# A change to a kernel

A Trainium2 kernel in Tile for eight cores. Each change is traced through the code before it is run; then its result is given, and at the end why.

## The inputs

From the reference program:

~~~python
D_MODEL = 1024
BATCH = 1
SEQ = 512
DEPTH = 2
GRID_W = 64
CTX_LEN = 256
N_MIXERS = 2
N_HEADS = 16
HEAD_DIM = D_MODEL // N_HEADS
D_FF = 2816
CONV_WIDTH = 31
WIN_R = 8
WIN_C = 16
N_MOD = 9
N_CONV_LAYERS = (DEPTH + 1) // 2
N_NA_LAYERS = DEPTH // 2
RMS_EPS = 1e-6
LN_EPS = 1e-5
MASK_VALUE = -1e30
kernel_name = 'hybrid_conformer_natten_dit_trunk'
_drawn_inputs = setup_float32
def setup_float32(seed: int = 0) -> dict:
    key = jax.random.key(0)
    ks = iter(jax.random.split(key, 32))
    def nrm(shape, scale):
        return jax.random.normal(next(ks), shape, jnp.float32) * scale
    D, F = D_MODEL, D_FF
    return {
        'x': nrm((BATCH, SEQ, D), 1.0),
        'c': nrm((BATCH, D), 1.0),
        'ctx': nrm((BATCH, CTX_LEN, D), 1.0),
        'c_ctx': nrm((D,), 1.0),
        'mod_w': nrm((DEPTH, D, N_MOD * D), 0.5 * D ** -0.5),
        'mod_b': nrm((DEPTH, N_MOD * D), 0.02),
        'norm_g': 1.0 + nrm((DEPTH, 3, D), 0.05),
        'ffn_w_gate': nrm((DEPTH, 2, D, F), D ** -0.5),
        'ffn_w_up': nrm((DEPTH, 2, D, F), D ** -0.5),
        'ffn_w_down': nrm((DEPTH, 2, F, D), F ** -0.5),
        'conv_w_pw1': nrm((N_CONV_LAYERS, D, 2 * D), D ** -0.5),
        'conv_b_pw1': nrm((N_CONV_LAYERS, 2 * D), 0.02),
        'conv_w_dw': nrm((N_CONV_LAYERS, CONV_WIDTH, D), CONV_WIDTH ** -0.5),
        'conv_b_dw': nrm((N_CONV_LAYERS, D), 0.02),
        'conv_ln_g': 1.0 + nrm((N_CONV_LAYERS, D), 0.05),
        'conv_ln_b': nrm((N_CONV_LAYERS, D), 0.02),
        'conv_w_pw2': nrm((N_CONV_LAYERS, D, D), D ** -0.5),
        'conv_b_pw2': nrm((N_CONV_LAYERS, D), 0.02),
        'na_w_qkv': nrm((N_NA_LAYERS, D, 3 * D), D ** -0.5),
        'na_b_qkv': nrm((N_NA_LAYERS, 3 * D), 0.02),
        'na_rpb': nrm((N_NA_LAYERS, N_HEADS, 2 * WIN_R - 1, 2 * WIN_C - 1), 0.1),
        'na_w_o': nrm((N_NA_LAYERS, D, D), D ** -0.5),
        'na_b_o': nrm((N_NA_LAYERS, D), 0.02),
        'final_g': 1.0 + nrm((D,), 0.05),
    }
def setup_float32(seed=0):
    import zlib
    import numpy as np
    out = dict(_drawn_inputs(seed))
    spreads = {}
    factors = {'norm_g': 3.039,
     'conv_b_pw1': 8.0,
     'conv_b_dw': 7.992,
     'conv_ln_g': 5.219,
     'conv_ln_b': 8.0,
     'conv_b_pw2': 8.0,
     'na_b_qkv': 8.0,
     'na_rpb': 8.0,
     'na_b_o': 8.0}
    for name, (base, spread) in spreads.items():
        noise = np.random.default_rng([zlib.crc32(name.encode()), seed]).standard_normal(out[name].shape)
        drawn = base * np.exp(spread * noise) if base else spread * noise
        out[name] = jnp.asarray(drawn.astype(out[name].dtype))
    for name, factor in factors.items():
        out[name] = (out[name] * factor).astype(out[name].dtype)
    return out
def setup_inputs():
    return {k: jnp.asarray(v).astype(jnp.bfloat16) for k, v in setup_float32(0).items()}
~~~

## The kernel

This version passes the check below.

~~~python
from collections import deque
from contextlib import ExitStack
import numpy as np
import ml_dtypes
from concourse import mybir
import concourse.bass as bass
BF = mybir.dt.bfloat16
F32 = mybir.dt.float32
U16 = mybir.dt.uint16
ACT = mybir.ActivationFunctionType
OP = mybir.AluOpType
AX = mybir.AxisListType
GROUPS = [list(range(8))]
RMS_EPS = 1e-6
LN_EPS = 1e-5
MASK_VALUE = -1e30
D = 1024
NT = 256
MSG = 264
FT = ((0, 128), (128, 128), (256, 96))
TAPS = 31
def input_shard_spec():
    a = ("core_a", "core_b", "hbm")
    return {
        "x": (None, None, a), "ctx": (None, None, a),
        "norm_g": (None, None, a),
        "ffn_w_gate": (None, None, None, a), "ffn_w_up": (None, None, None, a),
        "ffn_w_down": (None, None, a, None),
        "conv_w_dw": (None, None, a), "conv_b_dw": (None, a), "conv_ln_g": (None, a),
        "conv_ln_b": (None, a), "conv_w_pw2": (None, None, a), "conv_b_pw2": (None, a),
        "na_rpb": (None, a, None, None), "na_w_o": (None, None, a), "na_b_o": (None, a),
        "final_g": (a,),
    }
def _mask():
    out = np.zeros((128, 3, 8, 32), np.float32)
    for v, n in enumerate((0, 1, 3)):
        start = min(max(n * 16 - 8, 0), 32)
        for c in range(16):
            q0 = min(max(n * 16 + c - 8, 0), 48)
            kc = start + np.arange(32)
            row = np.where((kc >= q0) & (kc < q0 + 16), 0.0, MASK_VALUE)
            for r in range(8):
                out[127 - (16 * r + c), v] = row[None, :]
    return out.astype(ml_dtypes.bfloat16)
def kernel(tc, ins, outs):
    nc = tc.nc
    out = outs[0]
    ident_np = np.eye(128, dtype=np.float32).astype(ml_dtypes.bfloat16)
    const_np = np.concatenate([ident_np, ident_np[::-1]], axis=1)
    const_d = nc.inline_tensor(const_np, name="const_ident")
    mask_d = nc.inline_tensor(_mask().reshape(128, 768), name="const_mask")
    E = mybir.EngineType
    with ExitStack() as st:
        cpool = st.enter_context(tc.sbuf_pool(name="cpool", bufs=1))
        wpool = st.enter_context(tc.sbuf_pool(name="wpool", bufs=2))
        mpool = st.enter_context(tc.sbuf_pool(name="mpool", bufs=3))
        tpool = st.enter_context(tc.sbuf_pool(name="tpool", bufs=3))
        xpool = st.enter_context(tc.sbuf_pool(name="xpool", bufs=2))
        ppool = st.enter_context(tc.psum_pool(name="ppool", bufs=4))
        dpool = st.enter_context(tc.psum_pool(name="dpool", bufs=2))
        spool = st.enter_context(tc.psum_pool(name="spool", bufs=2))
        st.enter_context(tc.manual_schedule(engines={E.PE, E.Pool, E.SP, E.DVE, E.Activation}))
        load = nc.sync.dma_start
        xtok = cpool.tile([128, 6, 128], BF, name="xtok")
        load(out=xtok[:, 4:6, :], in_=ins["ctx"][0].rearrange("(t p) c -> p t c", p=128))
        load(out=xtok[:, 0:4, :], in_=ins["x"][0].rearrange("(t p) c -> p t c", p=128))
        pid = nc.sync.partition_id()
        crow = cpool.tile([16, 128], BF, name="crow")
        vrow = cpool.tile([24, 128], BF, name="vrow")
        lrow = cpool.tile([42, 128], BF, name="lrow")
        const = cpool.tile([128, 256], BF, name="const")
        vload = nc.scalar.dma_start
        vload(out=crow[0:8, :], in_=ins["c"][0].rearrange("(k c) -> k c", c=128))
        vload(out=crow[8:16, :], in_=ins["c_ctx"].rearrange("(k c) -> k c", c=128))
        vload(out=const[:], in_=const_d[:, :])
        vload(out=vrow[18:24, :], in_=ins["norm_g"].rearrange("i j c -> (i j) c"))
        pida = nc.scalar.partition_id()
        vload(out=vrow[0:18, :], in_=ins["mod_b"].rearrange("i (n c) -> (i n) c", c=D)[:, bass.ds(pida * 128, 128)])
        ident, flip = const[:, 0:128], const[:, 128:256]
        mod_w = ins["mod_w"].rearrange("i (k p) (n c) -> i n p k c", p=128, c=D)
        modw, ffw = {}, {}
        mine = lambda ap: ap[:, :, bass.ds(pid * 128, 128)]
        def load_mod(i, n):
            modw[i, n] = mpool.tile([128, 8, 128], BF, name=f"modw_{i}_{n}", tag="modw", bufs=6)
            return load(out=modw[i, n][:], in_=mine(mod_w[i, n]))
        def load_ffn(i, j):
            def part(which, h):
                if (i, j) not in ffw:
                    ffw[i, j] = (wpool.tile([128, 8, 352], BF, name=f"wg{i}{j}", tag="wg"),
                                 wpool.tile([128, 8, 352], BF, name=f"wu{i}{j}", tag="wu"),
                                 wpool.tile([128, 3, D], BF, name=f"wd{i}{j}", tag="wd"))
                t = ffw[i, j][which]
                if which < 2:
                    v = ins["ffn_w_up" if which else "ffn_w_gate"][i, j].rearrange("(k p) f -> p k f", p=128)
                    return load(out=t[:, 4 * h:4 * h + 4, :], in_=v[:, 4 * h:4 * h + 4, :])
                v = ins["ffn_w_down"][i, j]
                if h == 0:
                    return load(out=t[:, 0:2, :], in_=v[0:256, :].rearrange("(k p) c -> p k c", p=128))
                return load(out=t[0:96, 2, :], in_=v[256:352, :])
            return [lambda w=w, h=h: part(w, h) for w in range(3) for h in range(2)]
        load_mod(0, 1)
        load_mod(0, 0)
        def load_late():
            load(out=lrow[0:2, :], in_=ins["conv_b_pw1"][0].rearrange("(s c) -> s c", c=D)[:, bass.ds(pid * 128, 128)])
            for row, nm in ((2, "conv_b_dw"), (3, "conv_ln_g"), (4, "conv_ln_b"), (5, "conv_b_pw2"), (9, "na_b_o")):
                load(out=lrow[row:row + 1, :], in_=ins[nm][:, :])
            load(out=lrow[6:9, :], in_=ins["na_b_qkv"][0].rearrange("(s c) -> s c", c=D)[:, bass.ds(pid * 128, 128)])
            load(out=lrow[10:11, :], in_=ins["final_g"].rearrange("(o c) -> o c", o=1))
            load(out=lrow[11:42, :], in_=ins["conv_w_dw"][0])
        wpw1 = cpool.tile([128, 8, 2, 128], BF, name="wpw1")
        wpw2 = cpool.tile([128, 8, 128], BF, name="wpw2")
        wqkv = cpool.tile([128, 8, 3, 128], BF, name="wqkv")
        wo = cpool.tile([128, 8, 128], BF, name="wo")
        rp = cpool.tile([2, 512], BF, name="rp")
        mask = cpool.tile([128, 3, 256], BF, name="mask")
        wide = cpool.tile([128, 2, 8, 48], BF, name="wide")
        rpd = nc.dram_tensor("rpd", [2, 512], BF)
        nc.vector.memset(rp[:], 0.0)
        def load_cols(dst, src, s):
            return load(out=dst[:, :, s, :], in_=mine(src.rearrange("(k p) (s c) -> s p k c", p=128, c=D)[s]))
        def load_wide(h):
            for r in range(8):
                d = load(out=wide[16 * r:16 * r + 16, h, :, :], in_=bass.AP(rpd, h * 512 + 31 * r, [[1, 16], [31, 8], [1, 48]]))
            return d
        rows = lambda ap: ap.rearrange("(k p) c -> p k c", p=128)
        first = load_ffn(0, 0)
        queue = deque(
            [lambda n=n: load_mod(0, n) for n in (2, 3, 4)]
            + [lambda s=s: load_cols(wpw1, ins["conv_w_pw1"][0], s) for s in range(2)]
            + [lambda: load_mod(0, 5), lambda: load(out=wpw2[:], in_=rows(ins["conv_w_pw2"][0]))]
            + load_ffn(0, 1)
            + [lambda n=n: load_mod(0, n) for n in (6, 7)]
            + [lambda: load(out=rp[:, 16:481], in_=ins["na_rpb"][0].rearrange("h a b -> h (a b)")),
               lambda: load(out=rpd[:, :], in_=rp[:]),
               lambda: load_mod(0, 8), lambda: load_mod(1, 0), lambda: load_mod(1, 1),
               lambda: load(out=mask[:], in_=mask_d[:, :].rearrange("p (v f) -> p v f", v=3)),
               lambda: load_wide(0), lambda: load_wide(1)]
            + load_ffn(1, 0)
            + [lambda: load_mod(1, 2)]
            + [lambda s=s: load_cols(wqkv, ins["na_w_qkv"][0], s) for s in range(3)]
            + [lambda: load_mod(1, 3), lambda: load_mod(1, 4)]
            + [lambda: load(out=wo[:], in_=rows(ins["na_w_o"][0]))]
            + [lambda: load_mod(1, 5)]
            + load_ffn(1, 1)
            + [lambda n=n: load_mod(1, n) for n in (6, 7, 8)])
        order = mybir.DependencyInfo(mybir.DependencyClass.Sync, mybir.DependencyReason.DATA)
        def pump(after, n=1):
            for _ in range(min(n, len(queue))):
                d = queue.popleft()()
                tc.add_manual_dep(d.ins, after.ins.name, order, reason="load pacing")
        for f in first[0:2]:
            f()
        ones = cpool.tile([128, 1], BF, name="ones")
        nc.vector.memset(ones[:], 1.0)
        mhalf = cpool.tile([128, 4], F32, name="mhalf")
        nc.vector.memset(mhalf[:], -0.5)
        vec = cpool.tile([128, 66], F32, name="vec")
        p = spool.tile([128, 512], BF, name="vps", tag="sm")
        nc.tensor.transpose(p[:, 0:16], crow[:], ident[0:16, 0:16])
        scf = cpool.tile([128, 16], F32, name="scf")
        sc = cpool.tile([128, 2, 16], BF, name="sc")
        nc.scalar.activation(scf[:], p[:, 0:16], ACT.Silu)
        nc.vector.tensor_copy(sc[:, 0, :], scf[:])
        nc.vector.tensor_tensor(sc[:, 1, :], scf[:], sc[:, 0, :], op=OP.subtract)
        scv = sc[:].rearrange("p s (v k) -> p k (s v)", v=2)
        vcol = lambda r: vec[:, r:r + 1]
        MB, NG = 0, 18
        BPW1, BDW, LNG, LNB, BPW2, BQKV, BO, FG, WDW = 24, 26, 27, 28, 29, 30, 33, 34, 35
        xr = cpool.tile([128, 768], F32, name="xr")
        def load_x(t0, n):
            p = spool.tile([128, 512], BF, name="xps", tag="sm")
            for t in range(n):
                nc.tensor.transpose(p[:, t * 128:(t + 1) * 128], xtok[:, t0 + t, :], ident)
            nc.vector.tensor_copy(xr[:, t0 * 128:(t0 + n) * 128], p[:, 0:n * 128])
        mod = cpool.tile([128, 2, 9, 2], F32, name="mod")
        gsc = cpool.tile([128, 2, 3, 2], F32, name="gsc")
        hgate = cpool.tile([128, 2, 3, 2], F32, name="hgate")
        def make_mod(i, n):
            ps = spool.tile([128, 512], F32, name="mps", tag="sm")
            for k in range(8):
                nc.tensor.matmul(ps[:, 0:4], modw[i, n][:, k, :], scv[:, k, :], start=(k == 0), stop=(k == 7))
            nc.vector.tensor_scalar(mod[:, i, n, :], ps[:, 0:2], vcol(MB + 9 * i + n), None, op0=OP.add)
            nc.vector.tensor_tensor(mod[:, i, n, :], mod[:, i, n, :], ps[:, 2:4], op=OP.add)
            j = n // 3
            if n % 3 == 1:
                nc.vector.tensor_scalar(gsc[:, i, j, :], mod[:, i, n, :], 1.0, vcol(NG + 3 * i + j), op0=OP.add, op1=OP.mult)
            if n % 3 == 2:
                nc.vector.tensor_scalar(hgate[:, i, j, :], mod[:, i, n, :], 0.5, None, op0=OP.mult)
        load_x(4, 2)
        load_x(0, 4)
        xl = xr[:, 0:512].rearrange("p (r c) -> p r c", c=64)
        VIEW = {"X1": xr[:, 0:256], "X2": xr[:, 256:512], "C": xr[:, 512:768],
                "L": xl[:, :, 0:32], "R": xl[:, :, 32:64]}
        LANE = {"X1": 0, "X2": 1, "C": 2, "L": 0, "R": 1}
        def like(ap, g):
            return ap.rearrange("p (r c) -> p r c", c=32) if g in "LR" else ap
        def exchange(g, dst, src, **pattern):
            with tc.collective(replica_groups=GROUPS, shared_outs=[dst], sems=1, stream=LANE[g]) as cc:
                inc = cc.remote_dma_broadcast_einops(dst, src, remote_sem=cc.sems[0], **pattern)
                cc.wait_inc(cc.sems[0], inc, acquire=[dst])
        def gather(g, dst, src):
            exchange(g, dst.bitcast(U16), src.bitcast(U16), repeat="R p f -> S p R f")
        def halves(vals, cols):
            hi = tpool.tile([128, 2 * cols], BF, name="hi")
            lo = tpool.tile([128, 2 * cols], BF, name="lo")
            nc.vector.tensor_copy(hi[:], vals[:])
            nc.vector.tensor_tensor(lo[:], vals[:], hi[:], op=OP.subtract)
            return hi, lo
        def spread(g, parts, cols, name):
            ps = spool.tile([128, 512], F32, name="bps", tag="sm")
            for t in range(2 * cols):
                for s, h in enumerate(parts):
                    nc.tensor.matmul(ps[:, t * 128:(t + 1) * 128], h[:, t:t + 1].to_broadcast([128, 128]), ident, start=(s == 0), stop=(s == 1))
            sb = xpool.tile([128, cols * NT], F32, name=name, tag=f"spread{cols}_{LANE[g]}", bufs=1)
            nc.scalar.copy(sb[:], ps[:, 0:cols * NT])
            return sb
        def power(name, in_):
            n = in_.shape[1]
            r = tpool.tile([128, n], F32, name=name)
            nc.gpsimd.tensor_tensor(r[:], in_, mhalf[:, 0:n], op=OP.pow)
            return r
        def squares(g):
            sq = tpool.tile([128, NT], BF, name="sq")
            nc.scalar.activation(like(sq[:], g), VIEW[g], ACT.Square)
            return sq
        def sums(sq, dst):
            ps = spool.tile([128, 512], F32, name="ssps", tag="sm")
            for t in range(2):
                nc.tensor.matmul(ps[:, t:t + 1], sq[:, t * 128:(t + 1) * 128], ones[:], start=True, stop=True)
            nc.vector.tensor_copy(dst, ps[:, 0:2])
        def rms_of(sums):
            ss = tpool.tile([128, 2], F32, name="ss")
            nc.vector.tensor_reduce(ss[:], sums.rearrange("p r t -> p t r"), axis=AX.X, op=OP.add)
            nc.vector.tensor_scalar(ss[:], ss[:], 1.0 / D, RMS_EPS, op0=OP.mult, op1=OP.add)
            return power("rstd", ss[:])
        msgs = {}
        def norm_squares(g, i, j):
            msg = xpool.tile([128, MSG], BF, name=f"msg_{g}{i}{j}", tag=f"msg{LANE[g]}")
            msgs[g] = (msg, squares(g), f"{g}{i}{j}")
        def norm_scale(g, i, j):
            v = 1 if g == "C" else 0
            msg = msgs[g][0]
            last = nc.vector.tensor_scalar(like(msg[:, 0:NT], g), VIEW[g], gsc[:, i, j, v:v + 1], None, op0=OP.mult)
            nc.vector.tensor_copy(msg[:, NT:NT + 1], mod[:, i, 3 * j, v:v + 1])
            nc.vector.memset(msg[:, NT + 1:NT + 2], 0.0)
            nc.vector.memset(msg[:, NT + 6:MSG], 0.0)
            return last
        def pre_norm(g, i, j):
            norm_squares(g, i, j)
            norm_scale(g, i, j)
        def norm_sums(g):
            msg, sq, name = msgs[g]
            sums(sq, msg[:, NT + 2:NT + 6].bitcast(F32))
        def norm_gather(g):
            msg, sq, name = msgs[g]
            ev[g] = xpool.tile([128, 8, MSG], BF, name=f"ev_{name}", tag=f"ev{LANE[g]}", bufs=1)
            gather(g, ev[g][:], msg[:])
        def post_norm(g):
            norm_sums(g)
            norm_gather(g)
        def recv_norm(g, ev):
            r = rms_of(ev[:, :, NT + 2:NT + 6].bitcast(F32))
            return halves(r, 1)
        class Ffn:
            def __init__(self, g, i, j):
                self.g, self.i, self.j = g, i, j
                self.P = {}
                self.hid = None
            def mm(self, n):
                m, w = divmod(n, 2)
                mo, mw = FT[m]
                e, wt = ev[self.g], ffw[self.i, self.j][w]
                P = ppool.tile([128, 512], F32, name="P", tag="big")
                for k in range(8):
                    last = nc.tensor.matmul(P[:mw, 0:NT + 1], wt[:, k, mo:mo + mw], e[:, k, 0:NT + 1], start=(k == 0), stop=(k == 7))
                pump(last)
                self.P[n] = P
            def post(self, n):
                m, w = divmod(n, 2)
                mw, P, g = FT[m][1], self.P[n], self.g
                if self.hid is None:
                    self.hid = xpool.tile([128, 3, NT], BF, name=f"hid_{g}{self.i}{self.j}", tag=f"hid{LANE[g]}", bufs=1)
                t = tpool.tile([128, NT], F32, name="t")
                nc.vector.tensor_tensor(t[:mw], P[:mw, 0:NT], rb[g][:mw], op=OP.mult)
                if w == 0:
                    b = tpool.tile([128, 1], F32, name="b")
                    nc.vector.tensor_copy(b[:mw], P[:mw, NT:NT + 1])
                    self.sg = tpool.tile([128, NT], F32, name="sg")
                    nc.scalar.activation(self.sg[:mw], t[:mw], ACT.Silu, bias=b[:mw])
                else:
                    nc.vector.scalar_tensor_tensor(self.hid[:mw, m, :], t[:mw], P[:mw, NT:NT + 1], self.sg[:mw], op0=OP.add, op1=OP.mult)
            def up(self, first=0, hooks={}):
                for n in range(first, 6):
                    self.mm(n)
                    self.post(n)
                    if n in hooks:
                        hooks[n]()
            def down(self, hook=lambda: None):
                ffn_down(self.g, self.i, self.j, self.hid, hook)
        def ffn_down(g, i, j, hid, hook=lambda: None):
            wd = ffw[i, j][2]
            snd = xpool.tile([128, 8, NT], BF, name=f"snd_{g}{i}{j}", tag=f"snd{LANE[g]}", bufs=1)
            pss = [dpool.tile([128, 2, NT], F32, name="dn", tag="dn") for q in range(2)]
            def mms(ps, q, s, ms):
                for m in ms:
                    mw = FT[m][1]
                    nc.tensor.matmul(ps[:, s, :], wd[:mw, m, (2 * q + s) * 128:(2 * q + s + 1) * 128], hid[:mw, m, :], start=(m == 0), stop=(m == 2))
            mms(pss[0], 0, 0, (0, 1))
            mms(pss[1], 1, 0, (0, 1))
            for q in range(4):
                if q < 2:
                    ps = pss[q]
                    mms(ps, q, 0, (2,))
                else:
                    ps = dpool.tile([128, 2, NT], F32, name="dn", tag="dn")
                    mms(ps, q, 0, (0, 1, 2))
                mms(ps, q, 1, (0, 1, 2))
                nc.scalar.copy(snd[:, 2 * q:2 * q + 2, :], ps[:])
                if q == 1:
                    hook()
            rcv[g] = xpool.tile([128, 8, NT], BF, name=f"rcv_{g}{i}{j}", tag=f"rcv{LANE[g]}", bufs=1)
            exchange(g, rcv[g][:], snd[:], rearrange="R p S f -> S p R f")
        ev, rb, rcv, part = {}, {}, {}, {}
        def ffn_add(g):
            a4 = tpool.tile([128, 4, NT], BF, name="a4", bufs=2)
            a2 = tpool.tile([128, 2, NT], F32, name="a2", bufs=2)
            nc.vector.tensor_tensor(a4[:], rcv[g][:, 0:4, :], rcv[g][:, 4:8, :], op=OP.add)
            nc.vector.tensor_tensor(a2[:], a4[:, 0:2, :], a4[:, 2:4, :], op=OP.add)
            part[g] = a2
        def ffn_end(g, i, j):
            v = 1 if g == "C" else 0
            a2 = part[g]
            a1 = tpool.tile([128, NT], F32, name="a1", bufs=2)
            nc.vector.tensor_tensor(a1[:], a2[:, 0, :], a2[:, 1, :], op=OP.add)
            nc.vector.scalar_tensor_tensor(VIEW[g], like(a1[:], g), hgate[:, i, 2 * j:2 * j + 1, v], VIEW[g], op0=OP.mult, op1=OP.add)
        def send(g, i, j):
            pre_norm(g, i, j)
            post_norm(g)
        def recv_a(g):
            part[g, "r"] = recv_norm(g, ev[g])
        def recv_b(g):
            rb[g] = spread(g, part[g, "r"], 1, f"rb_{g}")
        def recv(g):
            recv_a(g)
            recv_b(g)
        def after(i, j):
            return (i, 1) if j == 0 else (i + 1, 0)
        def stream(blocks, first, before, after_last, hooks={}):
            prev = before
            for b, cur in enumerate(blocks):
                nxt = blocks[b + 1] if b + 1 < len(blocks) else None
                hk = dict(hooks.get(b, {}))
                cur.up(first, hk)
                if nxt:
                    nxt.mm(0)
                    recv_a(nxt.g)
                if prev:
                    ffn_add(prev[0])
                    ffn_end(*prev)
                if nxt:
                    cur.down(lambda: recv_b(nxt.g))
                    if prev:
                        pre_norm(prev[0], *after(*prev[1:]))
                    nxt.post(0)
                    nxt.mm(1)
                    nxt.post(1)
                    if prev:
                        post_norm(prev[0])
                    prev, first = (cur.g, cur.i, cur.j), 2
                else:
                    after_last(cur)
        for g in ("C", "X1", "X2"):
            norm_squares(g, 0, 0)
            norm_sums(g)
        p = spool.tile([128, 512], BF, name="vps", tag="sm")
        nc.tensor.transpose(p[:, 0:24], vrow[:], ident[0:24, 0:24])
        nc.vector.tensor_copy(vec[:, 0:24], p[:, 0:24])
        make_mod(0, 1)
        make_mod(0, 0)
        last = norm_scale("C", 0, 0)
        norm_gather("C")
        for f in first[2:6]:
            d = f()
            tc.add_manual_dep(d.ins, last.ins.name, order, reason="load pacing")
        load_late()
        norm_scale("X1", 0, 0)
        norm_scale("X2", 0, 0)
        recv_a("C")
        def late_vectors():
            p = spool.tile([128, 512], BF, name="vps", tag="sm")
            nc.tensor.transpose(p[:, 0:42], lrow[:], ident[0:42, 0:42])
            nc.vector.tensor_copy(vec[:, 24:66], p[:, 0:42])
        diag = cpool.tile([128, TAPS, 128], BF, name="diag")
        def make_diag(a, b):
            for w in range(a, b):
                nc.vector.tensor_scalar(diag[:, w, :], ident, vcol(WDW + w), None, op0=OP.mult)
        mods = lambda i, *ns: [make_mod(i, n) for n in ns]
        c00 = Ffn("C", 0, 0)
        c00.mm(0)
        recv_b("C")
        c00.post(0)
        norm_gather("X1")
        c00.mm(1)
        c00.post(1)
        def last00(cur):
            recv_a("C")
            pw1_mm("C", 1)
            cur.down(lambda: recv_b("C"))
            pre_norm("X1", 0, 1)
        up = {"X": cpool.tile([128, 512 + 30], BF, name="upx"), "C": cpool.tile([128, 256 + 30], BF, name="upc")}
        for k, n in (("X", 512), ("C", 256)):
            nc.gpsimd.memset(up[k][:, 0:15], 0.0)
            nc.gpsimd.memset(up[k][:, 15 + n:30 + n], 0.0)
        UPOS = {"X1": ("X", 0), "X2": ("X", 256), "C": ("C", 0)}
        pw1p = {}
        def pw1_mm(g, s):
            P = ppool.tile([128, 512], F32, name="A", tag="big")
            for k in range(8):
                nc.tensor.matmul(P[:, 0:NT + 1], wpw1[:, k, s, :], ev[g][:, k, 0:NT + 1], start=(k == 0), stop=(k == 7))
            pw1p[g, s] = P
        def pw1_post(g):
            A, B = pw1p[g, 0], pw1p[g, 1]
            bt = tpool.tile([128, 2], F32, name="bt")
            tg = tpool.tile([128, NT], F32, name="tgf")
            th = tpool.tile([128, NT], BF, name="th")
            ta = tpool.tile([128, NT], F32, name="taf")
            a = tpool.tile([128, NT], BF, name="a")
            nc.vector.tensor_scalar(bt[:, 1:2], B[:, NT:NT + 1], vcol(BPW1 + 1), 0.5, op0=OP.add, op1=OP.mult)
            nc.vector.tensor_tensor(tg[:], B[:, 0:NT], rb[g][:], op=OP.mult)
            nc.scalar.activation(th[:], tg[:], ACT.Tanh, bias=bt[:, 1:2], scale=0.5)
            nc.vector.tensor_scalar(bt[:, 0:1], A[:, NT:NT + 1], vcol(BPW1), None, op0=OP.add)
            nc.vector.tensor_tensor(ta[:], A[:, 0:NT], rb[g][:], op=OP.mult)
            nc.vector.tensor_scalar(a[:], ta[:], bt[:, 0:1], 0.5, op0=OP.add, op1=OP.mult)
            k, o = UPOS[g]
            nc.vector.scalar_tensor_tensor(up[k][:, 15 + o:15 + o + NT], th[:], 1.0, a[:], op0=OP.add, op1=OP.mult)
        uc, sevs, evv = {}, {}, {}
        cps = {}
        def conv(g, a=0, b=TAPS, hooks={}):
            k, o = UPOS[g]
            if a == 0:
                cps[g] = dpool.tile([128, 2, NT], F32, name="dn", tag="dn")
            for w in range(a, b):
                last = nc.tensor.matmul(cps[g][:, 0, :], diag[:, w, :], up[k][:, o + w:o + w + NT], start=(w == 0), stop=(w == TAPS - 1))
                if w in hooks:
                    hooks[w]()
            pump(last)
        def conv_post(g):
            ps = cps[g]
            u = xpool.tile([128, NT], BF, name=f"uc_{g}", tag=f"uc{LANE[g]}", bufs=1)
            sq = tpool.tile([128, NT], BF, name="csq")
            nc.vector.tensor_scalar(u[:], ps[:, 0, :], vcol(BDW), None, op0=OP.add)
            nc.scalar.activation(sq[:], ps[:, 0, :], ACT.Square, bias=vcol(BDW))
            uc[g] = (u, sq)
        def conv_sums(g):
            sp = spool.tile([128, 512], F32, name="ssps", tag="sm")
            for s, src in enumerate(uc[g]):
                for t in range(2):
                    nc.tensor.matmul(sp[:, 2 * s + t:2 * s + t + 1], src[:, t * 128:(t + 1) * 128], ones[:], start=True, stop=True)
            smsg = xpool.tile([128, 8], BF, name=f"smsg_{g}", tag=f"smsg{LANE[g]}", bufs=1)
            nc.vector.tensor_copy(smsg[:].bitcast(F32), sp[:, 0:4])
            sev = xpool.tile([128, 8, 8], BF, name=f"sev_{g}", tag=f"sev{LANE[g]}", bufs=1)
            gather(g, sev[:], smsg[:])
            sevs[g] = sev
        def ln_a(g):
            sev = sevs[g]
            s4 = tpool.tile([128, 4], F32, name="s4")
            nc.vector.tensor_reduce(s4[:], sev[:].bitcast(F32).rearrange("p r t -> p t r"), axis=AX.X, op=OP.add)
            mv = tpool.tile([128, 4], F32, name="mv")
            nc.vector.tensor_scalar(mv[:], s4[:], 1.0 / D, None, op0=OP.mult)
            m2 = tpool.tile([128, 2], F32, name="m2")
            nc.vector.tensor_tensor(m2[:], mv[:, 0:2], mv[:, 0:2], op=OP.mult)
            var = tpool.tile([128, 2], F32, name="var")
            nc.vector.scalar_tensor_tensor(var[:], mv[:, 2:4], LN_EPS, m2[:], op0=OP.add, op1=OP.subtract)
            r = power("lrstd", var[:])
            rn = tpool.tile([128, 4], F32, name="rn")
            nc.vector.tensor_copy(rn[:, 0:2], r[:])
            nc.vector.scalar_tensor_tensor(rn[:, 2:4], mv[:, 0:2], -1.0, r[:], op0=OP.mult, op1=OP.mult)
            part[g, "ln"] = halves(rn, 2)
        def ln_b(g):
            sb = spread(g, part[g, "ln"], 2, f"lnb_{g}")
            v1 = tpool.tile([128, NT], F32, name="v1")
            nc.vector.tensor_tensor(v1[:], uc[g][0][:], sb[:, 0:NT], op=OP.mult)
            v2 = tpool.tile([128, NT], F32, name="v2")
            nc.vector.tensor_tensor(v2[:], v1[:], sb[:, NT:2 * NT], op=OP.add)
            vm = xpool.tile([128, NT], BF, name=f"vm_{g}", tag=f"vm{LANE[g]}", bufs=1)
            nc.scalar.activation(vm[:], v2[:], ACT.Silu, bias=vcol(LNB), scale=vcol(LNG))
            e = xpool.tile([128, 8, NT], BF, name=f"evv_{g}", tag=f"rcv{LANE[g]}", bufs=1)
            gather(g, e[:], vm[:])
            evv[g] = e
        def proj(g, i, w, b):
            v = 1 if g == "C" else 0
            ps = ppool.tile([128, 512], F32, name="P", tag="big")
            e = evv[g]
            for k in range(8):
                nc.tensor.matmul(ps[:, 0:NT], w[:, k, :], e[:, k, :], start=(k == 0), stop=(k == 7))
            tmp = tpool.tile([128, NT], F32, name="ptmp")
            nc.vector.tensor_scalar(tmp[:], ps[:, 0:NT], vcol(b), mod[:, i, 5, v:v + 1], op0=OP.add, op1=OP.mult)
            nc.vector.tensor_tensor(VIEW[g], like(tmp[:], g), VIEW[g], op=OP.add)
        def run(*fs):
            return lambda: [f() for f in fs]
        stream([c00, Ffn("X1", 0, 0), Ffn("X2", 0, 0)], 2, None, last00,
               {0: {2: lambda: norm_gather("X2")},
                1: {2: lambda: mods(0, 2, 3, 4), 4: late_vectors},
                2: {2: lambda: make_diag(0, 8), 3: lambda: make_diag(8, 16), 4: lambda: make_diag(16, 24), 5: lambda: make_diag(24, 31)}})
        pw1_mm("C", 0)
        pw1_post("C")
        post_norm("X1")
        mods(0, 5, 6)
        def x2_end():
            ffn_add("X2")
            ffn_end("X2", 0, 0)
            recv_a("X1")
            pre_norm("X2", 0, 1)
        conv("C", hooks={2: x2_end, 24: lambda: post_norm("X2")})
        pw1_mm("X1", 1)
        conv_post("C")
        recv_b("X1")
        pw1_mm("X1", 0)
        conv_sums("C")
        pw1_post("X1")
        mods(0, 7, 8)
        recv_a("X2")
        pw1_mm("X2", 1)
        recv_b("X2")
        pw1_mm("X2", 0)
        ln_a("C")
        pw1_post("X2")
        conv("X1", 0, 16, {13: lambda: ln_b("C")})
        conv("X1", 16, TAPS)
        conv_post("X1")
        def c_ready():
            proj("C", 0, wpw2, BPW2)
            pre_norm("C", 0, 2)
        conv("X2", hooks={6: lambda: conv_sums("X1"), 20: c_ready})
        conv_post("X2")
        ln_a("X1")
        norm_sums("C")
        norm_gather("C")
        conv_sums("X2")
        ln_b("X1")
        recv_a("C")
        def x1_ready():
            proj("X1", 0, wpw2, BPW2)
            pre_norm("X1", 0, 2)
        def x2_ready():
            proj("X2", 0, wpw2, BPW2)
            pre_norm("X2", 0, 2)
        c01 = Ffn("C", 0, 1)
        c01.mm(0)
        recv_b("C")
        c01.post(0)
        c01.up(1, {1: run(lambda: ln_a("X2")), 2: run(x1_ready, lambda: ln_b("X2")), 4: lambda: post_norm("X1")})
        x2_ready()
        c01.down(lambda: recv_a("X1"))
        post_norm("X2")
        x101 = Ffn("X1", 0, 1)
        x101.mm(0)
        recv_b("X1")
        x101.post(0)
        def last10(cur):
            recv_a("C")
            qkv_mm("C", 1)
            cur.down(lambda: recv_b("C"))
            pre_norm("X1", 1, 1)
        bias = cpool.tile([128, 2, 3, 256], BF, name="bias")
        def make_bias():
            for h in range(2):
                for v, off in enumerate((16, 8, 0)):
                    nc.vector.tensor_tensor(bias[:, h, v, :].rearrange("p (j m) -> p j m", m=32), wide[:, h, :, off:off + 32],
                                            mask[:, v, :].rearrange("p (j m) -> p j m", m=32), op=OP.add)
        kT = cpool.tile([128, 768], BF, name="kT")
        qb = cpool.tile([128, 4, 8, 16], BF, name="qb")
        vb = cpool.tile([128, 4, 8, 32], BF, name="vb")
        vc = cpool.tile([128, NT], BF, name="vc")
        POS = {"X1": 0, "X2": 256, "C": 512}
        START = (0, 8, 24, 32)
        qkvp = {}
        def qkv_mm(g, s):
            ps = ppool.tile([128, 512], F32, name="G", tag="big")
            for k in range(8):
                nc.tensor.matmul(ps[:, 0:NT + 1], wqkv[:, k, s, :], ev[g][:, k, 0:NT + 1], start=(k == 0), stop=(k == 7))
            qkvp[g, s] = ps
        def qkv_post(g, s):
            ps = qkvp[g, s]
            bt = tpool.tile([128, 1], F32, name="bq")
            t = tpool.tile([128, NT], F32, name="tgf")
            if s == 0:
                nc.vector.tensor_scalar(bt[:], ps[:, NT:NT + 1], vcol(BQKV + s), 0.125, op0=OP.add, op1=OP.mult)
            else:
                nc.vector.tensor_scalar(bt[:], ps[:, NT:NT + 1], vcol(BQKV + s), None, op0=OP.add)
            nc.vector.tensor_tensor(t[:], ps[:, 0:NT], rb[g][:], op=OP.mult)
            rows = slice(0, 4) if g == "X1" else slice(4, 8)
            if s == 0:
                nc.scalar.activation(qb[:, :, rows, :].rearrange("p n r c -> p r n c"), t[:].rearrange("p (r n c) -> p r n c", r=4, n=4), ACT.Identity, bias=bt[:], scale=0.125)
            elif s == 1:
                nc.scalar.activation(kT[:, POS[g]:POS[g] + NT], t[:], ACT.Identity, bias=bt[:])
            elif g == "C":
                nc.scalar.activation(vc[:], t[:], ACT.Identity, bias=bt[:])
            else:
                tv = t[:].rearrange("p (r c) -> p r c", c=64)
                for n in range(4):
                    nc.vector.tensor_scalar(vb[:, n, rows, :], tv[:, :, START[n]:START[n] + 32], bt[:], None, op0=OP.add)
        kg = kT[:, 0:512].rearrange("p (r c) -> p r c", c=64)
        vtok = cpool.tile([128, 10, 128], BF, name="vtok")
        def vtrans(slots):
            p = spool.tile([128, 512], BF, name="vtps", tag="sm")
            for n, s in enumerate(slots):
                if s >= 8:
                    src = vc[:, (s - 8) * 128:(s - 7) * 128]
                else:
                    src = vb[:, s // 2, 4 * (s % 2):4 * (s % 2) + 4, :].rearrange("p r c -> p (r c)")
                nc.tensor.transpose(p[:, n * 128:(n + 1) * 128], src, ident)
            step = slots[1] - slots[0]
            nc.vector.tensor_copy(vtok[:, slots[0]:slots[-1] + 1:step, :], p[:, 0:len(slots) * 128].rearrange("p (n c) -> p n c", c=128))
        stream([x101, Ffn("X2", 0, 1), Ffn("C", 1, 0), Ffn("X1", 1, 0), Ffn("X2", 1, 0)], 1, ("C", 0, 1), last10,
               {0: {3: lambda: mods(1, 0, 1)}, 3: {2: lambda: mods(1, 2, 3, 4), 3: make_bias}})
        qkv_mm("C", 2)
        qkv_post("C", 1)
        qkv_post("C", 2)
        post_norm("X1")
        mods(1, 5, 6)
        vtrans((8, 9))
        ffn_add("X2")
        ffn_end("X2", 1, 0)
        recv_a("X1")
        pre_norm("X2", 1, 1)
        qkv_mm("X1", 2)
        recv_b("X1")
        post_norm("X2")
        qkv_mm("X1", 1)
        qkv_mm("X1", 0)
        for s in (2, 1, 0):
            qkv_post("X1", s)
        mods(1, 7, 8)
        vtrans((0, 2, 4, 6))
        recv_a("X2")
        qkv_mm("X2", 2)
        recv_b("X2")
        qkv_mm("X2", 1)
        qkv_mm("X2", 0)
        for s in (1, 0, 2):
            qkv_post("X2", s)
        om = {g: xpool.tile([128, NT], BF, name=f"om_{g}", tag=f"vm{LANE[g]}", bufs=1) for g in "LR"}
        pairs = [(n, h) for n in range(4) for h in range(2)]
        live = {}
        def scores(n, h):
            hs = slice(64 * h, 64 * h + 64)
            S = ppool.tile([128, 512], F32, name="S", tag="big")
            ql = qb[hs, n, :, :].rearrange("p r c -> p (r c)")
            nc.tensor.matmul(S[:, 0:256], ql, kg[hs, :, START[n]:START[n] + 32], start=True, stop=False)
            nc.tensor.matmul(S[:, 0:256], flip, bias[:, h, (0, 1, 1, 2)[n], :], start=False, stop=True)
            nc.tensor.matmul(S[:, 256:512], ql, kT[hs, 512:768], start=True, stop=True)
            nmx = tpool.tile([128, 1], F32, name="nmx")
            nc.vector.tensor_reduce(nmx[:], S[:], axis=AX.X, op=OP.max, negate=True)
            P = tpool.tile([128, 512], BF, name="Pr")
            sm = tpool.tile([128, 1], F32, name="sme")
            nc.scalar.activation(P[:], S[:], ACT.Exp, bias=nmx[:], accum_out=sm[:])
            rs = tpool.tile([128, 1], F32, name="rse")
            nc.vector.reciprocal(rs[:], sm[:])
            dg = tpool.tile([128, 128], BF, name="dg")
            nc.vector.tensor_scalar(dg[:], ident, rs[:], None, op0=OP.mult)
            live[n, h] = (P, dg)
        def values(n, h):
            hs = slice(64 * h, 64 * h + 64)
            P, dg = live[n, h]
            if h == 0:
                live[n] = dpool.tile([128, 2, NT], F32, name="dn", tag="dn")
            ops = live[n]
            T = ppool.tile([128, 512], F32, name="T", tag="big")
            for c in range(4):
                nc.tensor.matmul(T[:, c * 128:(c + 1) * 128], P[:, c * 128:(c + 1) * 128], dg[:], start=True, stop=True)
            PT = tpool.tile([128, 512], BF, name="PT")
            nc.scalar.copy(PT[:], T[:])
            live[n, h] = PT
        def outputs(n, h):
            hs = slice(64 * h, 64 * h + 64)
            PT, ops = live[n, h], live[n]
            for c in range(4):
                slot = 2 * n + c if c < 2 else 6 + c
                nc.tensor.matmul(ops[hs, 0, 0:128], vtok[:, slot, hs], PT[:, c * 128:(c + 1) * 128], start=(c == 0), stop=(c == 3))
            if h == 1:
                g = "LR"[n // 2]
                omv = om[g][:].rearrange("p (r c) -> p r c", c=32)
                nc.vector.tensor_copy(omv[:, :, 16 * (n % 2):16 * (n % 2) + 16], ops[:, 0, 0:128].rearrange("p (r c) -> p r c", c=16))
                if n % 2 == 1:
                    evv[g] = xpool.tile([128, 8, NT], BF, name=f"evo_{g}", tag=f"rcv{LANE[g]}", bufs=1)
                    gather(g, evv[g][:], om[g][:])
        for n in range(len(pairs) + 3):
            if n < len(pairs):
                scores(*pairs[n])
            if n == 0:
                vtrans((1, 3, 5, 7))
            if 2 <= n < len(pairs) + 2:
                values(*pairs[n - 2])
            if n >= 3:
                outputs(*pairs[n - 3])
        proj("L", 1, wo, BO)
        send("L", 1, 2)
        proj("R", 1, wo, BO)
        send("R", 1, 2)
        recv_a("L")
        ov = out[0].rearrange("(t r s c) d -> t s r c d", t=2, r=4, s=2, c=32)
        fe = {}
        fin = {}
        def final_end(g):
            ffn_end(g, 1, 1)
            y = tpool.tile([128, NT], BF, name="yf")
            nc.vector.tensor_scalar(like(y[:], g), VIEW[g], vcol(FG), None, op0=OP.mult)
            fin[g] = (y, squares(g))
        def final_send(g):
            y, sq = fin[g]
            msg = xpool.tile([128, 260], BF, name=f"fmsg_{g}", tag=f"fmsg{LANE[g]}", bufs=1)
            p = spool.tile([128, 512], BF, name="ftps", tag="sm")
            for t in range(2):
                nc.tensor.transpose(p[:, t * 128:(t + 1) * 128], y[:, t * 128:(t + 1) * 128], ident)
            nc.vector.tensor_copy(msg[:, 0:256], p[:, 0:256])
            sums(sq, msg[:, 256:260].bitcast(F32))
            fe[g] = xpool.tile([128, 8, 260], BF, name=f"fe_{g}", tag=f"ev{LANE[g]}", bufs=1)
            gather(g, fe[g][:], msg[:])
        def final_store(g):
            r = rms_of(fe[g][:, :, 256:260].bitcast(F32))
            o = xpool.tile([128, 2, D], BF, name=f"o_{g}", tag=f"o{LANE[g]}", bufs=1)
            for t in range(2):
                nc.vector.tensor_scalar(o[:, t, :].rearrange("p (r c) -> p r c", c=128), fe[g][:, :, t * 128:(t + 1) * 128], r[:, t:t + 1], None, op0=OP.mult)
                for q in range(4):
                    nc.sync.dma_start(out=ov[t, "LR".index(g), q], in_=o[32 * q:32 * q + 32, t, :])
        l11, r11 = Ffn("L", 1, 1), Ffn("R", 1, 1)
        l11.mm(0)
        recv_b("L")
        l11.post(0)
        l11.up(1)
        r11.mm(0)
        recv_a("R")
        l11.down(lambda: recv_b("R"))
        r11.post(0)
        r11.up(1)
        ffn_add("L")
        final_end("L")
        r11.down(lambda: final_send("L"))
        final_store("L")
        ffn_add("R")
        final_end("R")
        final_send("R")
        final_store("R")
~~~

## The check

Each version is built for the chip and then run in the instruction-level simulator with its race detector on. The run must end, and the outputs must be finite and agree with the reference within bounds. A version can fail by a data race, a semaphore race, a deadlock, NaN or inf, wrong values, a read of memory that it has not written, or a refusal by the build. The simulator fills memory that was never written with NaN and refuses most reads of bytes that still belong to an earlier tile. Tile gives a tile its slot at its first write; tiles of one tag take their slots in the order in which the code first writes them, while other ready work may be reordered; a deadlock over slots is found when the kernel is built.

## Change 1, to the kernel above

~~~diff
--- before.py
+++ after.py
@@ -127,20 +127,19 @@
         queue = deque(
             [lambda n=n: load_mod(0, n) for n in (2, 3, 4)]
             + [lambda s=s: load_cols(wpw1, ins["conv_w_pw1"][0], s) for s in range(2)]
-            + [lambda: load_mod(0, 5), lambda: load(out=wpw2[:], in_=rows(ins["conv_w_pw2"][0]))]
+            + [lambda n=n: load_mod(0, n) for n in (5, 6, 7)]
+            + [lambda: load(out=wpw2[:], in_=rows(ins["conv_w_pw2"][0]))]
             + load_ffn(0, 1)
-            + [lambda n=n: load_mod(0, n) for n in (6, 7)]
-            + [lambda: load(out=rp[:, 16:481], in_=ins["na_rpb"][0].rearrange("h a b -> h (a b)")),
+            + [lambda: load_mod(0, 8), lambda: load_mod(1, 0), lambda: load_mod(1, 1),
+               lambda: load(out=rp[:, 16:481], in_=ins["na_rpb"][0].rearrange("h a b -> h (a b)")),
                lambda: load(out=rpd[:, :], in_=rp[:]),
-               lambda: load_mod(0, 8), lambda: load_mod(1, 0), lambda: load_mod(1, 1),
                lambda: load(out=mask[:], in_=mask_d[:, :].rearrange("p (v f) -> p v f", v=3)),
                lambda: load_wide(0), lambda: load_wide(1)]
             + load_ffn(1, 0)
             + [lambda: load_mod(1, 2)]
             + [lambda s=s: load_cols(wqkv, ins["na_w_qkv"][0], s) for s in range(3)]
-            + [lambda: load_mod(1, 3), lambda: load_mod(1, 4)]
+            + [lambda n=n: load_mod(1, n) for n in (3, 4, 5)]
             + [lambda: load(out=wo[:], in_=rows(ins["na_w_o"][0]))]
-            + [lambda: load_mod(1, 5)]
             + load_ffn(1, 1)
             + [lambda n=n: load_mod(1, n) for n in (6, 7, 8)])
         order = mybir.DependencyInfo(mybir.DependencyClass.Sync, mybir.DependencyReason.DATA)
@@ -262,8 +261,9 @@
             r = rms_of(ev[:, :, NT + 2:NT + 6].bitcast(F32))
             return halves(r, 1)
         class Ffn:
-            def __init__(self, g, i, j):
+            def __init__(self, g, i, j, pace=(2, 3, 4)):
                 self.g, self.i, self.j = g, i, j
+                self.pace = pace
                 self.P = {}
                 self.hid = None
             def mm(self, n):
@@ -273,7 +273,8 @@
                 P = ppool.tile([128, 512], F32, name="P", tag="big")
                 for k in range(8):
                     last = nc.tensor.matmul(P[:mw, 0:NT + 1], wt[:, k, mo:mo + mw], e[:, k, 0:NT + 1], start=(k == 0), stop=(k == 7))
-                pump(last)
+                if n in self.pace:
+                    pump(last)
                 self.P[n] = P
             def post(self, n):
                 m, w = divmod(n, 2)
@@ -393,9 +394,12 @@
         diag = cpool.tile([128, TAPS, 128], BF, name="diag")
         def make_diag(a, b):
             for w in range(a, b):
-                nc.vector.tensor_scalar(diag[:, w, :], ident, vcol(WDW + w), None, op0=OP.mult)
+                if w % 2:
+                    nc.vector.tensor_scalar(diag[:, w, :], ident, vcol(WDW + w), None, op0=OP.mult)
+                else:
+                    nc.scalar.activation(diag[:, w, :], ident, ACT.Copy, scale=vcol(WDW + w))
         mods = lambda i, *ns: [make_mod(i, n) for n in ns]
-        c00 = Ffn("C", 0, 0)
+        c00 = Ffn("C", 0, 0, pace=(0, 1, 2, 3, 4))
         c00.mm(0)
         recv_b("C")
         c00.post(0)
@@ -443,7 +447,7 @@
                 last = nc.tensor.matmul(cps[g][:, 0, :], diag[:, w, :], up[k][:, o + w:o + w + NT], start=(w == 0), stop=(w == TAPS - 1))
                 if w in hooks:
                     hooks[w]()
-            pump(last)
+            pump(last, 3)
         def conv_post(g):
             ps = cps[g]
             u = xpool.tile([128, NT], BF, name=f"uc_{g}", tag=f"uc{LANE[g]}", bufs=1)
@@ -499,13 +503,13 @@
         def run(*fs):
             return lambda: [f() for f in fs]
         stream([c00, Ffn("X1", 0, 0), Ffn("X2", 0, 0)], 2, None, last00,
-               {0: {2: lambda: norm_gather("X2")},
-                1: {2: lambda: mods(0, 2, 3, 4), 4: late_vectors},
-                2: {2: lambda: make_diag(0, 8), 3: lambda: make_diag(8, 16), 4: lambda: make_diag(16, 24), 5: lambda: make_diag(24, 31)}})
+               {0: {2: lambda: norm_gather("X2"), 5: late_vectors},
+                1: {2: lambda: mods(0, 2, 3, 4), 3: lambda: make_diag(0, 3), 4: lambda: make_diag(3, 6), 5: lambda: make_diag(6, 9)},
+                2: {2: lambda: make_diag(9, 15), 3: lambda: make_diag(15, 21), 4: lambda: make_diag(21, 26), 5: lambda: make_diag(26, 31)}})
         pw1_mm("C", 0)
         pw1_post("C")
         post_norm("X1")
-        mods(0, 5, 6)
+        mods(0, 5, 6, 7)
         def x2_end():
             ffn_add("X2")
             ffn_end("X2", 0, 0)
@@ -518,7 +522,6 @@
         pw1_mm("X1", 0)
         conv_sums("C")
         pw1_post("X1")
-        mods(0, 7, 8)
         recv_a("X2")
         pw1_mm("X2", 1)
         recv_b("X2")
@@ -549,7 +552,7 @@
         c01.mm(0)
         recv_b("C")
         c01.post(0)
-        c01.up(1, {1: run(lambda: ln_a("X2")), 2: run(x1_ready, lambda: ln_b("X2")), 4: lambda: post_norm("X1")})
+        c01.up(1, {1: run(lambda: ln_a("X2"), lambda: mods(0, 8)), 2: run(x1_ready, lambda: ln_b("X2")), 4: lambda: post_norm("X1")})
         x2_ready()
         c01.down(lambda: recv_a("X1"))
         post_norm("X2")
@@ -578,7 +581,8 @@
         def qkv_mm(g, s):
             ps = ppool.tile([128, 512], F32, name="G", tag="big")
             for k in range(8):
-                nc.tensor.matmul(ps[:, 0:NT + 1], wqkv[:, k, s, :], ev[g][:, k, 0:NT + 1], start=(k == 0), stop=(k == 7))
+                last = nc.tensor.matmul(ps[:, 0:NT + 1], wqkv[:, k, s, :], ev[g][:, k, 0:NT + 1], start=(k == 0), stop=(k == 7))
+            pump(last, 2 if g == "C" else 1)
             qkvp[g, s] = ps
         def qkv_post(g, s):
             ps = qkvp[g, s]
@@ -618,7 +622,7 @@
         qkv_post("C", 1)
         qkv_post("C", 2)
         post_norm("X1")
-        mods(1, 5, 6)
+        mods(1, 5)
         vtrans((8, 9))
         ffn_add("X2")
         ffn_end("X2", 1, 0)
@@ -631,7 +635,7 @@
         qkv_mm("X1", 0)
         for s in (2, 1, 0):
             qkv_post("X1", s)
-        mods(1, 7, 8)
+        mods(1, 6, 7, 8)
         vtrans((0, 2, 4, 6))
         recv_a("X2")
         qkv_mm("X2", 2)
~~~

### Trace

1. The hunks in order.
   - The load queue is reordered: tag `modw` (6 slots), `wpw2`, `rp`, `rpd`, `wo`.
   - `Ffn` gains `pace`, and `mm(n)` pumps only for listed n.
   - `make_diag` sends even taps to ScalarE; tile `diag`.
   - `c00` paces on 0 to 4.
   - `conv` pumps 3 per call.
   - In the first `stream`, `late_vectors` moves to block 0 and `make_diag` is spread over blocks 1 and 2.
   - `mods(0, 5, 6, 7)` replaces 5, 6; the later `mods(0, 7, 8)` goes; `mods(0, 8)` enters the `c01` hook 1.
   - `qkv_mm` now pumps, 2 for "C" and 1 otherwise.
   - `mods(1, 5)` and later `mods(1, 6, 7, 8)` replace the old split.

2. The new queue, numbered: 1-3 mod (0,2)(0,3)(0,4); 4-5 `wpw1`; 6-8 mod (0,5)(0,6)(0,7); 9 `wpw2`; 10-15 ffn(0,1); 16-18 mod (0,8)(1,0)(1,1); 19 `rp`; 20 `rpd`; 21 `mask`; 22-23 `wide`; 24-29 ffn(1,0); 30 mod (1,2); 31-33 `wqkv`; 34-36 mod (1,3)(1,4)(1,5); 37 `wo`; 38-43 ffn(1,1); 44-46 mod (1,6)(1,7)(1,8). Nothing from the old list is missing or repeated.

3. Is each load issued before its reader? With fewer pumps in `mm`, `modw[i, n]` could be absent when `make_mod` looks it up, or a weight tile unwritten. The pumps in code order:
   - `c00.mm(0)` and `mm(1)` give 1, 2; `c00.up(2)` gives 3, 4, 5 at n = 2, 3, 4.
   - X1(0,0) gives 6, 7, 8; X2(0,0) gives 9, 10, 11. Their `mm(0)` and `mm(1)` give none.
   - `conv("C")` gives 12-14; the two X1 calls 15-17 and 18-20; `conv("X2")` 21-23.
   - `c01` gives 24-26; X1(0,1) 27-29; X2(0,1) 30-32; C(1,0) 33-35; X1(1,0) 36-38; X2(1,0) 39-41.
   - `qkv_mm("C", 1)` in `last10` gives 42-43, `qkv_mm("C", 2)` 44-45, `qkv_mm("X1", 2)` 46. Later pumps find an empty queue, where `min(n, len(queue))` is 0.

4. Readers against that list. `mods(0, 2, 3, 4)` runs in X1(0,0) after its n = 2, and needs 1-3, issued in `c00`. `pw1_mm("C", 1)` in `last00` needs item 5; present. `mods(0, 5, 6, 7)` follows the first stream and needs 6-8; present. `c_ready` needs 9. `c01.mm(0)` needs ffn(0,1), finished at 15 in `conv("X1", 0, 16)`. `mods(0, 8)` needs 16. `mods(1, 0, 1)` in X1(0,1) needs 17 and 18. C(1,0)'s `mm(0)` is traced after X2(0,1)'s `up`, and 24-29 finish in X1(0,1).

5. The later readers: `mods(1, 2, 3, 4)` sits in X1(1,0) hook 2 and needs 30, 34, 35; 35 came in C(1,0). `make_bias` in X1(1,0) needs 21-23. `qkv_mm("C", 1)` needs 32, and segment 33 serves `qkv_mm("C", 2)`. `mods(1, 5)` needs 36. `mods(1, 6, 7, 8)` is traced after all three X1 `qkv_mm` calls, so 46 is there. `proj("L", 1, wo, BO)` needs 37, and `l11` needs 38-43. No reader is ahead of its writer.

6. Does a `modw` load wait on a slot whose release lies behind it? First-write order is (0,1)(0,0)(0,2)(0,3)(0,4)(0,5), then six slots are reused. (0,6) and (0,7) take the slots of (0,1) and (0,0), read before `c00`. (0,8)(1,0)(1,1) take (0,2)(0,3)(0,4), read in X1(0,0), while the loads come in `conv("X1")`. (1,2) at X2(0,1) needs (0,5); (1,3) and (1,4) at C(1,0) need (0,6) and (0,7): all read by `mods(0, 5, 6, 7)`. (1,5) at X1(1,0) needs (0,8), read in the `c01` hook. (1,6) and (1,7) need (1,0) and (1,1), read in X1(0,1); (1,8) needs (1,2), read in X1(1,0) hook 2. Every wait points backwards in program order, so SP never blocks on work that needs a later SP load.

7. The `wg`/`wu`/`wd` tags have 2 slots. ffn(1,0) starts at `c01.mm(2)`, after `last00` issued the last `down` on ffn(0,0). ffn(1,1) starts at X1(1,0)'s n = 4; the last reader of ffn(0,1), X2(0,1)'s `down`, was traced after C(1,0)'s `mm(0)` and before C(1,0) went on. `wd` of ffn(1,1) comes later still. That also closes backwards.

8. Several loads now hang on one matmul by `tc.add_manual_dep(d.ins, after.ins.name, order, ...)`. The named matmul is earlier in program order in each case, and in `conv` `last` is bound by w = 15 or 30 before the pump.

9. `rp`, `rpd`, `wide` lose the modw loads between them. Could `load_wide` read `rpd` before the store lands? The Trainium skill's DMA page says two DMAs through one engine are not ordered, so distance never supplied an order. The order has to come from tracked accesses: `load(out=rpd[:, :], in_=rp[:])` writes tensor `rpd`, and `bass.AP(rpd, ...)` reads the same handle, in the same sequence. Before too, `rp` and `rpd` were consecutive items. Tile derives read-after-write waits from those accesses and makes the semaphores; the change removes no such edge.

10. `late_vectors` in block 0 hook 5: `lrow` rows 0-1, 2-4, 5, 6-8, 9, 10 and 11-41 are all loaded by `load_late()`, traced before `c00.mm(0)`. The dict key 5 is reached by `range(2, 6)`. Its `sm` PSUM tile is copied out at once to `vec[:, 24:66]`, so the 2-slot tag keeps rotating. The `make_diag` calls now start in block 1 hook 3, after that write.

11. `make_diag` ranges: 0-3, 3-6, 6-9, 9-15, 15-21, 21-26, 26-31; the taps 0 to 30 are covered once. Is the ScalarE form legal? `nc.scalar.activation(diag[:, w, :], ident, ACT.Copy, scale=vcol(WDW + w))` takes a [128, 1] fp32 SBUF scale; the ScalarE page allows scale as a per-partition pointer, lists copy as a filler function in every set, and the result is ident times the tap rounded to bf16, as on VectorE. The bias is the default immediate. DVE and ACT write disjoint 256-byte slices; `conv("C")` comes after the last range and its matmuls wait on both writers.

12. Modulation values: `gsc[0,2]` from n = 7 and shift n = 6 precede `pre_norm("C", 0, 2)`; `hgate[0,2]` from n = 8 precedes the first `ffn_end("C", 0, 1)`, which follows X1(0,1)'s `up`. For layer 1, n = 5 precedes `proj("L", ...)`, and 6, 7 precede `send("L", 1, 2)`. The `mps` tiles in the `c01` hook are consumed immediately by VectorE. The exchange sequence is untouched, so the lanes pair up as before.

13. Weighing: values, slots and issue order all close. The riskiest new access is `modw[1, 8]`, loaded by the last useful pump in `qkv_mm("X1", 2)` into the slot of (1,2); it closes on `3: {2: lambda: mods(1, 2, 3, 4)` and on `mods(1, 6, 7, 8)` standing after that pump. The forecast is a pass, with small residual doubt on the Copy operand and the `rpd` tracking.

Verdict before the run: it passes the check (chance of passing: 90 in 100).

### Result

The version passed the check.

## Why change 1 passed

A near version read memory that it had not written, or went out of bounds:

~~~text
concourse.bass_interp.WorkerFailure: Worker process crashed during simulation: 1 (exit code 1), 2 (exit code 1), 3 (exit code 1), 4 (exit code 1), 5 (exit code 1), 6 (exit code 1), 7 (exit code 1), 8 (exit code 1)
Worker 1 raised RuntimeError: Attempt to read data for sbuf tensor diag_266 (id: 43) accessed memory that's uninitialized
(The other workers' errors are in this exception's `raised`, and on stderr.)
~~~

From that version to this one:

~~~diff
--- before.py
+++ after.py
@@ -506,5 +506,5 @@
                {0: {2: lambda: norm_gather("X2"), 5: late_vectors},
                 1: {2: lambda: mods(0, 2, 3, 4), 3: lambda: make_diag(0, 3), 4: lambda: make_diag(3, 6), 5: lambda: make_diag(6, 9)},
-                2: {1: lambda: make_diag(9, 13), 2: lambda: make_diag(13, 17), 3: lambda: make_diag(17, 22), 4: lambda: make_diag(22, 27), 5: lambda: make_diag(27, 31)}})
+                2: {2: lambda: make_diag(9, 15), 3: lambda: make_diag(15, 21), 4: lambda: make_diag(21, 26), 5: lambda: make_diag(26, 31)}})
         pw1_mm("C", 0)
         pw1_post("C")
~~~

The likeliest place to break was the respread `make_diag`: each slice of `diag` is written only if its hook is reached. In `stream`, `cur.up(first, hk)` runs `range(first, 6)` and fires a hook only under `if n in hooks`. The call passes 2 for the first block, and `prev, first = (cur.g, cur.i, cur.j), 2` sets 2 for later ones, so only keys 2 to 5 fire.

The line `2: {2: lambda: make_diag(9, 15), 3: lambda: make_diag(15, 21), 4: lambda: make_diag(21, 26), 5: lambda: make_diag(26, 31)}` uses reachable keys. With 0-3, 3-6 and 6-9 in block 1, it writes taps 0 to 30 once, before `conv("C")`.

The near version put `make_diag(9, 13)` under key 1. Chunk 1 of that block is issued by `nxt.mm(1)` and `nxt.post(1)`, outside `up`, so the call never ran and taps 9 to 12 stayed unwritten. The message names `diag_266` as uninitialized; the first such read is likely the `w` = 9 matmul of `conv("C")`. The rule comes from the code: an unreached key is dropped silently. The message confirms the unwritten read.

The trace in hindsight. The forecast was right. Step 11 decided it by counting taps 0 to 30, with step 10 noting that `range(2, 6)` reaches key 5. Neither tested block 2's keys 2, 3, 4 and 5 against `first`; they are reached, so the conclusion stands, but the near fault's mechanism was only half examined. The recount gives 46 queue items, the last at `qkv_mm("X1", 2)`, and the six-slot `modw` rotation as stated. Step 9's tracking of `rpd` and step 11's default bias rest on unprinted lines; the result settles both for the simulator, while a chip run is not run.

To carry over. When tile writes are moved among hooks keyed by a loop index, check every key against the loop's actual start and end in that block, then check that the reached calls together write every slice read later.
